# A change to a kernel

A Trainium2 kernel in Tile. Each change is traced through the code before it is run; then its result is given, and at the end why.

## The inputs

From the reference program:

~~~python
D_MODEL = 1024
BATCH = 1
SEQ = 512
DEPTH = 2
DEC_BATCH = 8
DEC_SEQ = 4
PAST_LEN = 4096
PAGE_SIZE = 128
N_META = 16
MIX_WIDTH = D_MODEL // 2
GLA_HEADS = 4
GLA_DV = MIX_WIDTH // GLA_HEADS
GLA_DK = GLA_DV // 2
GLA_GATE_RANK = 16
GLA_GATE_NORM = 16.0
GLA_CHUNK = 16
SSM_HEAD_DIM = 64
SSM_HEADS = MIX_WIDTH // SSM_HEAD_DIM
SSM_GROUPS = 2
SSM_STATE = 64
SSM_CONV = 4
SSM_CONV_DIM = MIX_WIDTH + 2 * SSM_GROUPS * SSM_STATE
SSM_CHUNK = 128
RET_HEADS = 4
RET_DV = MIX_WIDTH // RET_HEADS
RET_DK = RET_DV // 2
RET_CHUNK = 128
ROPE_BASE = 10000.0
D_FF = 4 * D_MODEL
ALPHA = (2 * DEPTH) ** 0.25
BETA = (8 * DEPTH) ** -0.25
N_BRANCH = 3
SPLIT_SIZES = (GLA_HEADS * GLA_DK, GLA_HEADS * GLA_DK, MIX_WIDTH, MIX_WIDTH, GLA_GATE_RANK,
               MIX_WIDTH, SSM_CONV_DIM, SSM_HEADS,
               RET_HEADS * RET_DK, RET_HEADS * RET_DK, MIX_WIDTH, MIX_WIDTH,
               N_BRANCH * D_MODEL)
D_IN_PROJ = sum(SPLIT_SIZES)
~~~

The reference program's inputs, by name, type and shape:

~~~text
x_prompt: float32 [1, 512, 1024]
x_sample: float32 [8, 4, 1024]
state_gla: float32 [2, 8, 4, 64, 128]
state_ssm: float32 [2, 8, 8, 64, 64]
state_conv: float32 [2, 8, 3, 768]
state_ret: float32 [2, 8, 4, 64, 128]
meta_tokens: float32 [16, 1024]
ln_in_w: float32 [1024]
ln_in_b: float32 [1024]
w_in: float32 [2, 1024, 7448]
w_gla_a2: float32 [2, 16, 256]
b_gla_a: float32 [2, 256]
w_gla_norm: float32 [2, 128]
conv_w: float32 [2, 4, 768]
conv_b: float32 [2, 768]
dt_bias: float32 [2, 8]
a_log: float32 [2, 8]
d_skip: float32 [2, 8]
w_ssm_norm: float32 [2, 512]
w_gla_out: float32 [2, 512, 1024]
w_ssm_out: float32 [2, 512, 1024]
w_ret_out: float32 [2, 512, 1024]
w_o: float32 [2, 1024, 1024]
ln1_w: float32 [2, 1024]
ln1_b: float32 [2, 1024]
w_ff1: float32 [2, 1024, 4096]
b_ff1: float32 [2, 4096]
w_ff2: float32 [2, 4096, 1024]
b_ff2: float32 [2, 1024]
ln2_w: float32 [2, 1024]
ln2_b: float32 [2, 1024]
~~~

## The kernel

This version passes the check below. Parts that the changes do not touch are left out, as marked.

~~~python
from contextlib import ExitStack
from itertools import cycle
import numpy as np
import concourse.bass as bass
import concourse.tile as tile
from concourse import mybir
from concourse._compat import with_exitstack
F32 = mybir.dt.float32
F32R = mybir.dt.float32r
I32 = mybir.dt.int32
U8 = mybir.dt.uint8
AF = mybir.ActivationFunctionType
ALU = mybir.AluOpType
AX = mybir.AxisListType
PSUM = bass.MemoryType.PSUM
D = 1024
DEPTH = 2
SEQ = 512
NB = 8
NS = 4
NMETA = 16
PAST = 4096
TP = NMETA + SEQ
T = TP + NB * NS
ALPHA = (2 * DEPTH) ** 0.25
KT = D // 128
HALF = NMETA + SEQ // 2
NRAW, NSPLIT, AHEAD = 3, 3, 2
FIRST, WHOLE_O, WHOLE_2 = 8, 3, 3
SOON = 3
WARM = 20, 12, 8
LN_RATES = 2.777, 2.777, 2.777, 2.777, 2.36
RATES = 0.702, 0.858, 0.628
GAP = {'ln0': 5.0, 'ln1': 0.2, 'ln2': 3.2, 'ln3': 1.0, 'lnk': 0.49, 'x0': 0.5, 'x1': 1.0, 'h0g': 0.84, 'h0r': 0.84, 'h1g': 1.5, 'h1r': 1.5, 'hcg': 0.72, 'hcr': 0.72, 'hsg': 2.1, 'hsr': 2.1, 'hug': 0.85, 'hur': 0.85, 'htg': 0.5, 'htr': 0.5, 'ga': 1.25, 'gg': 1.4, 'lv0': 1.0, 'lv1': 1.0, 'lv2': 1.0, 'lv3': 1.0, 'lv4': 1.0, 'lv5': 1.0, 'lv6': 2.5, 'lv7': 1.0, 'lv8': 1.0, 'dc0': 1.0, 'dc1': 3.0, 'rs0': 1.0, 'rs1': 1.0, 's0': 0.6, 's1': 0.8, 'sa': 1.0, 'sb': 0.7, 'sb0': 1.3, 'sc': 1.0, 't0': 2.25, 't1': 0.65, 'tj0': 0.42, 'tj1': 0.4, 't2': 1.6, 't3': 1.0, 'res': 3.0, 'y': 0.5, 'acc': 0.5, 'both': 0.5}
OFF_GQK, OFF_GV, OFF_GR, OFF_GA = 0, 512, 1024, 1536
OFF_Z, OFF_XBC, OFF_DT = 1552, 2064, 2832
OFF_RQK, OFF_RV, OFF_RG, OFF_GATE = 2840, 3352, 3864, 4376
def _const_tables():
# ... lines 39 to 55 left out
        for h2 in range(2):
# ... lines 57 to 68 left out
    for n, a in (("rd", rd), ("qd", qd), ("kd", kd), ("kdm", kdm), ("qds", qds), ("kds", kds), ("gp", gp), ("rds", rds), ("rdm", rdm)):
        c[n] = a.reshape(128, -1)
    tok, half = i % 32, i // 64
    c["bm"] = (tok[:, None] // 4 == np.arange(8)[None]) * 1.0
    c["bq"] = (tok[:, None] // 4 == 4 * half[:, None] + np.arange(4)[None]) * 1.0
    c["hm"] = (i[:, None] // 32 % 2 == np.arange(2)[None]) * 1.0
    perm = np.zeros((128, 64))
    for n in range(64):
        h, b, u = n // 32, n % 32 // 4, n % 4
        perm[32 * (b % 4) + 8 * (b // 4) + 4 * h + u, n] = 1
    c["perm"] = perm
    for name, m in (("mle4", b4 & (j[:, None] <= j[None])), ("mgt4", b4 & (j[:, None] > j[None])),
                    ("ms2", b4 & (j[:, None] // 2 < j[None] // 2))):
        c[name] = np.concatenate([m, m, m, m], 0)
    m8m = np.zeros((128, 16))
    m8m[0:16] = m8m[32:48] = c["m8"][0:16, 0:16]
    c["m8m"] = m8m
    off, cols, n = {}, [], 0
    for k, a in c.items():
        off[k] = (n, a.shape[1])
        n += a.shape[1]
        cols.append(a.astype(np.float32))
    pm = np.zeros((128, 9, 128), np.float32)
    for n, lv in enumerate((4, 2, 1)):
        pm[:, n] = (s // (2 * lv) == t // (2 * lv)) & (s // lv < t // lv)
    pm[:, 3] = s == t
    for n in range(4):
        pm[0:16, 4 + n, 0:16] = pm[32:48, 4 + n, 0:16] = pm[0:16, n, 0:16]
    pm[0:64, 8, 0:32] = np.tile(pm[0:32, 2, 0:32], (2, 1))
    pm[0:64, 8, 32:64] = np.tile(pm[0:32, 3, 0:32], (2, 1))
    inv = np.power(np.float32(10000.0), -(np.arange(32, dtype=np.float32) / np.float32(32))).astype(np.float32)
    pos = np.concatenate([np.arange(TP), np.tile(PAST + np.arange(NS), NB)]).astype(np.float32)
    ang = (pos[None, :] * inv[:, None]).astype(np.float32)
    cos, sin = np.cos(ang).astype(np.float32), np.sin(ang).astype(np.float32)
    rot = np.stack([np.tile(cos, (4, 1)), np.concatenate([-sin, sin, -sin, sin], 0)], 1)
    return {"consts": np.ascontiguousarray(np.concatenate(cols, 1)), "masks": pm,
            "rot": np.ascontiguousarray(rot.astype(np.float32))}, off
COFF = _const_tables()[1]
NCONST = sum(n for _, n in COFF.values())
_FEAT = {"gqk": (OFF_GQK, 4), "gv": (OFF_GV, 4), "gr": (OFF_GR, 4), "xbc": (OFF_XBC, 6), "z": (OFF_Z, 4),
         "rqk": (OFF_RQK, 4), "rv": (OFF_RV, 4), "rg": (OFF_RG, 4)}
UNITS = {}
for _l in range(DEPTH):
    _keys = [(_l, nm, i) for nm, (_, n) in _FEAT.items() for i in range(n)]
    for _br in range(3):
        for _m in range(4):
            _keys += [(_l, "gate", _br, 2 * _m), (_l, "gate", _br, 2 * _m + 1), (_l, "proj", _br, _m)]
    _keys += [(_l, "w_o", m) for m in range(8)]
    for _h in range(2):
        _keys += [(_l, "ff1", _h, m) for m in range(16)] + [(_l, "ff2", _h, m, k) for m in range(8) for k in range(2)]
    for _k in _keys:
        UNITS[_k] = len(UNITS)
_PARS = (("ln1_w", 8), ("ln1_b", 8), ("ln2_w", 8), ("ln2_b", 8), ("b_ff1", 32), ("b_ff2", 8), ("b_gla_a", 2),
         ("w_gla_norm", 1), ("conv_b", 6), ("w_ssm_norm", 4), ("conv_w", 24))
PCOL = {("ln_in_w", 0): 0, ("ln_in_b", 0): 8}
NPAR = 16
for _l in range(DEPTH):
    for _nm, _n in _PARS:
        PCOL[_nm, _l] = NPAR
        NPAR += _n
def _lay_out(inp):
    a = {k: np.asarray(v) for k, v in inp.items()}
    f = a["w_in"].dtype
    def cols(m, c0, n):
        return m[:, c0:c0 + n].reshape(-1, 128, n).transpose(1, 0, 2).reshape(128, -1)
    w = np.empty((len(UNITS), 128, 1024), f)
    outs = ("w_gla_out", "w_ssm_out", "w_ret_out")
    for key, u in UNITS.items():
        l, kind = key[:2]
        if kind in _FEAT:
            w[u] = cols(a["w_in"][l], _FEAT[kind][0] + 128 * key[2], 128)
        elif kind == "gate":
            w[u] = cols(a["w_in"][l], OFF_GATE + D * key[2] + 128 * key[3], 128)
        elif kind == "proj":
            w[u] = cols(a[outs[key[2]]][l], 256 * key[3], 256)
        elif kind == "w_o":
            w[u] = cols(a["w_o"][l], 128 * key[2], 128)
        elif kind == "ff1":
            w[u] = cols(a["w_ff1"][l], 2048 * key[2] + 128 * key[3], 128)
        else:
            r0 = 2048 * key[2] + 1024 * key[4]
            w[u] = cols(a["w_ff2"][l][r0:r0 + 1024], 128 * key[3], 128)
    adt = np.stack([np.concatenate([a["w_in"][l][:, OFF_GA:OFF_GA + 16], a["w_in"][l][:, OFF_DT:OFF_DT + 8]], 1)
                    .reshape(KT, 128, 24).transpose(1, 0, 2) for l in range(DEPTH)])
    tok = np.concatenate([a["meta_tokens"], a["x_prompt"][0], a["x_sample"].reshape(NB * NS, D)], 0)
    x = tok.T.reshape(KT, 128, T).transpose(1, 0, 2)
    par = [None] * NPAR
    for (nm, l), c in PCOL.items():
        v = a[nm] if nm.startswith("ln_in") else a[nm][l]
        for i, row in enumerate(v.reshape(-1, 128)):
            par[c + i] = row
    hpar = np.stack([a["dt_bias"], a["a_log"], a["d_skip"]])
    hist = np.zeros((DEPTH, 128, 6, 59), f)
    hist[..., 3:].reshape(DEPTH, 128, 6, NB, 7)[..., 0:3] = a["state_conv"].reshape(DEPTH, NB, 3, 6, 128).transpose(0, 4, 3, 1, 2)
    out = {"w": w, "adt": adt, "x": x, "par": np.stack(par, 1), "hpar": np.broadcast_to(hpar, (128,) + hpar.shape), "hist": hist,
           "a2": a["w_gla_a2"], "state_gla": a["state_gla"], "state_ssm": a["state_ssm"], "state_ret": a["state_ret"]}
    return {k: np.ascontiguousarray(v) for k, v in out.items()}
_OUTS = [("y", (128, KT, T - NMETA)), ("conv", (DEPTH, 128, 6, 59)), ("state_gla_prompt", (2, 1, 4, 64, 128)),
         ("state_gla_sample", (2, 8, 4, 64, 128)), ("state_ssm_prompt", (2, 1, 8, 64, 64)),
         ("state_ssm_sample", (2, 8, 8, 64, 64)), ("state_ret_prompt", (2, 1, 4, 64, 128)),
         ("state_ret_sample", (2, 8, 4, 64, 128))]
def _collect(r):
    y = r["y"].transpose(2, 1, 0).reshape(T - NMETA, D)
    cv = r["conv"].transpose(0, 3, 2, 1).reshape(DEPTH, 59, 768)
    cs = cv[:, 3:].reshape(DEPTH, NB, 7, 768)[:, :, 4:7]
    return (np.ascontiguousarray(y[:SEQ].reshape(1, SEQ, D)), np.ascontiguousarray(y[SEQ:].reshape(NB, NS, D)),
            r["state_gla_prompt"], r["state_gla_sample"], r["state_ssm_prompt"], r["state_ssm_sample"],
            np.ascontiguousarray(cv[:, None, 0:3]), np.ascontiguousarray(cs), r["state_ret_prompt"], r["state_ret_sample"])
def bc(ap, axis, n):
    u = ap.unsqueeze(axis)
    shape = list(u.shape)
    shape[axis] = n
    return u.to_broadcast(shape)
def sl(a, n=64):
    return slice(n * a, n * a + n)
class Background:
    def __init__(self):
        self.q = []
        self.soon = []
        self.credit = 0.0
        self.rate = 0.0
        self.wait = 0.0
    def add(self, gen):
        self.q.append(gen)
        return gen
    def one(self):
        while self.q:
            try:
                self.wait = next(self.q[0]) or 1.0
                return True
            except StopIteration:
                self.q.pop(0)
        self.wait = 0.0
        return False
    def flush(self):
        while self.soon:
            self.soon.pop(0)()
    def slot(self, weight):
        for _ in range(min(SOON, len(self.soon))):
            self.soon.pop(0)()
        self.credit += self.rate * weight
        while self.credit >= self.wait:
            self.credit -= self.wait
            if not self.one():
                self.credit = 0.0
                return
    def drain(self, gen=None):
        while self.q and (gen is None or gen in self.q):
            if not self.one():
                break
        self.flush()
        self.credit = 0.0
def together(a, b):
    live = [a, b]
    while live:
        for g in list(live):
            try:
                yield GAP["both"] * (next(g) or 1.0)
            except StopIteration:
                live.remove(g)
@with_exitstack
def decoder_step_kernel(ctx: ExitStack, tc: tile.TileContext, I, O):
    nc = tc.nc
    act, dve, pool, pe, sp = nc.scalar, nc.vector, nc.gpsimd, nc.tensor, nc.sync
    def mkpool(name, bufs=1, **k):
        return ctx.enter_context(tc.tile_pool(name=name, bufs=bufs, **k))
    cp = mkpool("const")
    big = mkpool("big")
    wp = mkpool("w", 2)
    tp = mkpool("tmp")
    ps = mkpool("ps", 3, space=PSUM)
    ctx.enter_context(tc.manual_schedule())
    def slab(tag, dt=F32, n=4):
        return big.tile([128, n, T], dt, tag=tag, name=tag)
    def T4(tag, shape, dt=F32, bufs=1):
        return tp.tile(shape, dt, tag=tag, name=tag, bufs=bufs)
    def dps():
        return ps.tile([128, 512], F32, tag="d", name="dps", bufs=3)
    def sps():
        return ps.tile([128, 2, 512], F32, tag="s", name="sps", bufs=1)
    def mps():
        return ps.tile([128, 512], F32, tag="m", name="mps", bufs=3)
    def mm(out, lhsT, rhs, start=True, stop=True):
        pe.matmul(out, lhsT=lhsT, rhs=rhs, start=start, stop=stop)
    def first_part(ap):
        return ap.base_partition() if callable(ap.base_partition) else ap.base_partition
    def transpose(out, in_):
        p, b = in_.shape[0], first_part(in_)
        if first_part(out):
            mm(out, in_, ident[b:b + p, b:b + p])
        else:
            pe.transpose(out, in_=in_, identity=ident[b:b + p, b:b + p])
    def tt(e, out, a, b, op):
        e.tensor_tensor(out=out, in0=a, in1=b, op=op)
    def ts(e, out, a, s1, op0, s2=None, op1=None):
        if op1 is None:
            e.tensor_scalar(out=out, in0=a, scalar1=s1, scalar2=None, op0=op0)
        else:
            e.tensor_scalar(out=out, in0=a, scalar1=s1, scalar2=s2, op0=op0, op1=op1)
    def stt(out, a, s, b, op0, op1):
        dve.scalar_tensor_tensor(out=out, in0=a, scalar=s, in1=b, op0=op0, op1=op1)
    def fn(out, in_, f, **k):
        act.activation(out=out, in_=in_, func=f, **k)
    M, A, S = ALU.mult, ALU.add, ALU.subtract
    XH = big.tile([128, KT, T], F32R, tag="XH", name="XH")
    XL = big.tile([128, KT, T], F32R, tag="XL", name="XL")
    X = slab("X", n=KT)
    ones = cp.tile([128, 128], F32, name="ones")
    dve.memset(ones, 1.0)
    mhalf = cp.tile([128, 10], F32, name="mhalf")
    dve.memset(mhalf, -0.5)
    full = ((0, HALF), (HALF, T - HALF))
    parcol = cp.tile([128, NPAR], F32, name="parcol")
    cst = cp.tile([128, NCONST], F32, name="cst")
    cmf = slab("xbc", n=6).rearrange("p k t -> p (k t)")[:, 0:1152].rearrange("p (n t) -> p n t", n=9)
    hpar = cp.tile([128, 3, 2, 8], F32, name="hpar")
    def warm(n):
        p = mps()
        for _ in range(n):
            mm(p[:, 0:128], ones, ones)
    def load_x(half):
        c0, n = full[half]
        for k in range(0, KT, 2):
            sp.dma_start(out=X[:, k:k + 2, c0:c0 + n], in_=I["x"][:, k:k + 2, c0:c0 + n])
    load_x(0)
    warm(WARM[0])
    sp.dma_start(out=cst[:, 0:128], in_=I["consts"][:, 0:128])
    sp.dma_start(out=parcol, in_=I["par"])
    def load_rest():
        load_x(1)
        sp.dma_start(out=cst[:, 128:], in_=I["consts"][:, 128:])
        sp.dma_start(out=cmf, in_=I["masks"])
        sp.dma_start(out=hpar, in_=I["hpar"])
    def C(name):
        o, n = COFF[name]
        return cst[:, o:o + n]
    def C2(name):
        return C(name).rearrange("p (a t) -> p a t", a=2)
    def par(nm, l, k=0, n=1):
        o = PCOL[nm, l] + k
        return parcol[:, o:o + n]
    ident, mle, mgt = C("ident"), C("mle"), C("mgt")
    cm8 = cp.tile([128, 9, 128], U8, name="cm8")
    mgt_r = cp.tile([128, 128], F32R, name="mgt_r")
    aneg, dsk = hpar[:, 1], hpar[:, 2]
    dsks = cp.tile([64, 2, 4], F32, name="dsks")
    S_h = cp.tile([128, 2, 128], F32, name="S_h")
    S_s = cp.tile([128, 4, 64], F32, name="S_s")
    def prepare():
        dve.tensor_copy(out=cm8, in_=cmf)
        for l in range(DEPTH):
            for nm, n in (("conv_w", 24), ("conv_b", 6), ("w_gla_norm", 1)):
                ts(dve, par(nm, l, 0, n), par(nm, l, 0, n), 0.5, M)
        fn(aneg, aneg, AF.Exp)
        ts(dve, aneg, aneg, -1.0, M)
        for g in range(2):
            dve.tensor_copy(out=dsks[sl(g, 32)], in_=dsk[sl(g, 32), :, 4 * g:4 * g + 4])
        fn(mgt_r, mgt, AF.Copy)
    def rsqrt(y, v):
        tt(pool, y, v, mhalf[0:v.shape[0], 0:v.shape[1]], ALU.pow)
    seq = []
    last_use = []
    place = []
    class Stream:
        def __init__(self):
            self.n_load = 0
            self.n_split = 0
            self.raw = {}
            self.out = {}
            self.held = {}
        def load(self, n):
            while self.n_load < min(n, len(seq)):
                key = seq[self.n_load]
                m, src = (KT * 24, I["adt"][key[0]].rearrange("p k c -> p (k c)")) if key[1] == "adt" else (1024, I["w"][UNITS[key]])
                raw = wp.tile([128, m], F32, tag="raw", name="raw", bufs=NRAW)
                sp.dma_start(out=raw, in_=src)
                self.raw[self.n_load] = raw
                self.n_load += 1
        def room(self, now):
            tag, since = place[self.n_split]
            held = self.held.setdefault(tag, [])
            n = NSPLIT if tag is None else 1
            if now < since or len(held) >= n and last_use[held[-n]] >= now:
                return False
            held.append(self.n_split)
            return True
        def ahead(self, now, most=1 << 30):
            most = min(len(seq), most, self.n_split + AHEAD)
            while self.n_split < most and self.room(now):
                self.load(self.n_split + 1)
                raw = self.raw.pop(self.n_split)
                m = raw.shape[1]
                tag = place[self.n_split][0]
                if seq[self.n_split][1] == "adt":
                    both = wp.tile([128, KT, 48], F32R, tag="wh", name="wh", bufs=NSPLIT)
                    wh, wl = both[:, :, 0:24], both[:, :, 24:48]
                    raw = raw.rearrange("p (k c) -> p k c", k=KT)
                elif tag in (0, 1):
                    cols = slice(T - 256 + 128 * tag, T - 128 + 128 * tag)
                    wh, wl = XH[:, :, cols], XL[:, :, cols]
                    raw = raw.rearrange("p (k c) -> p k c", k=KT)
                elif tag is None:
                    wh = wp.tile([128, m], F32R, tag="wh", name="wh", bufs=NSPLIT)
                    wl = wp.tile([128, m], F32R, tag="wl", name="wl", bufs=NSPLIT)
                else:
                    both = slab(tag, F32R).rearrange("p k t -> p (k t)")
                    wh, wl = both[:, 0:m], both[:, m:2 * m]
                fn(wh, raw, AF.Copy)
                tt(dve, wl, raw, wh.bitcast(F32), S)
                self.out[self.n_split] = (wh, wl) if seq[self.n_split][1] != "adt" else (both.rearrange("p k c -> p (k c)"),)
                self.n_split += 1
                self.load(self.n_split + NRAW - 1)
    bg = Background()
    plan = []
    def item(keys, emit, again=None, where=((None, 0),)):
        idx = again or list(range(len(seq), len(seq) + len(keys)))
        if not again:
            seq.extend(keys)
            last_use.extend([0] * len(keys))
            place.extend(where)
        for i in idx:
            last_use[i] = len(plan)
        plan.append((idx, emit))
        return idx
    def ctl(f):
        plan.append(([], f))
    def twice(lst, between, side=1, tags=(), since=0):
# ... lines 396 to 399 left out
        for h in range(2):
            order = list(range(n)) if h == 0 else list(range(old, n)) + list(range(old))
            while order:
                now = [order.pop(0) for _ in range(min(side, n) if len(order) == n else 1)]
                emits = [lst[i][1] for i in now]
                def emit(ws, emits=emits, h=h):
                    live = [e([w], (h,)) for e, w in zip(emits, ws)]
                    beside[0] = len(live) > 1
                    while live:
                        for g in list(live):
                            try:
                                next(g)
                            except StopIteration:
                                live.remove(g)
                    beside[0] = False
                    yield
                again = [idx[i] for i in now] if h and now[0] >= old else None
                idx.update(zip(now, item([k for i in now for k in lst[i][0]], emit, again, () if again else [next(places) for _ in now])))
            between(h)
    def tiles(lst, first=0, tags=(), since=0):
        if first:
            twice(lst[:first], lambda h: h or ctl(bg.drain), side=2, tags=tags, since=since)
        for keys, emit in lst[first:]:
            item(keys, lambda ws, emit=emit: emit(ws, (0, 1)))
    beside = [False]
    def dense(ws, nk, c, xh, xl, spl, halves, evac, m=128, two=None):
# ... lines 426 to 434 left out
        for h in halves:
            c0, n = spl[h]
            begin, end = two is None or h not in two, two is None or h in two
            p = dps() if begin else two[h]
            for i in range(4):
# ... lines 440 to 452 left out
    def x_dense(ws, spl, halves, evac, m=128):
        return dense(ws, KT, 0, lambda k: XH[:, k], lambda k: XL[:, k], spl, halves, evac, m)
    flip = [0]
    def copy_any(out, in_, scale=None):
        flip[0] ^= 1
        if flip[0]:
            fn(out, in_, AF.Copy, scale=1.0 if scale is None else scale)
        elif scale is None:
            dve.tensor_copy(out=out, in_=in_)
        else:
            ts(dve, out, in_, scale, M)
    def th():
        return T4("th", [128, 288], bufs=2)
    def silu2(out, p):
        n = p.shape[-1]
        t = th()[:, 0:n]
        fn(t, p, AF.Tanh, scale=0.5)
        stt(out, t, 1.0, p, A, M)
    def norm_gen(sums, c0, n, wn, bn, l, last=False, alone=False, first=False):
        cols = slice(c0, c0 + n)
        nc_ = (n + 127) // 128
        at = lambda c: min(128 * c, n - 128)
# ... lines 475 to 493 left out
        yield GAP["ln2"]
        pb = (dps() if first or alone else mps())[:, 0:n], sps()[:, 0, 0:n]
        for i in range(2):
            for c in range(nc_):
                mm(pb[i][:, 128 * c:min(128 * c + 128, n)], st[:, i, c:c + 1].to_broadcast([128, 128]), ident[:, 128 * c - at(c):128])
        if first:
            warm(WARM[2])
        rsb = T4("yt", [128, 288])[:, 0:n]
        fn(rsb, pb[0], AF.Copy)
        yield GAP["ln3"]
        shifts = {}
        for s in range(KT + 2):
            if s < KT:
                xk, k = X[:, s, cols], s
                shifts[k] = mps()[:, 0:n]
                fn(shifts[k], pb[1], AF.Identity, scale=par(wn, l, k), bias=par(bn, l, k))
                if alone and k % 3 == 0 or first and k % 2 == 0:
                    tt(dve, xk, xk, pb[0], M)
                else:
                    tt(pool, xk, xk, rsb, M)
            k = s - 1
            if 0 <= k < KT:
                xk = X[:, k, cols]
                stt(xk, xk, par(wn, l, k), shifts.pop(k), M, A)
                m = 2 if alone else 4
                if not last:
                    fn(XH[:, k, cols], xk, AF.Copy)
                elif k % m == m - 1:
                    (sp, act)[not alone and k // m].dma_start(out=O["y"][:, k - m + 1:k + 1, c0 - NMETA:c0 - NMETA + n], in_=X[:, k - m + 1:k + 1, cols])
            k = s - 2
            if 0 <= k and not last:
                tt(dve, XL[:, k, cols], X[:, k, cols], XH[:, k, cols].bitcast(F32), S)
            yield GAP["lnk"]
        norming[0] = False
    def x_norm(c0, n, e1, e2):
        s1, s2, q = (slab(g)[:, :, 0:n] for g in ("r", "z", "Q1"))
        for i in range(0, KT, 2):
            x = X[:, i:i + 2, c0:c0 + n]
            o = q[:, i % 4:i % 4 + 2] if i else s2[:, 0:2]
            fn(o, x, AF.Square)
            if i:
                tt(e1, s1[:, 0:2], s1[:, 0:2] if i > 2 else X[:, 0:2, c0:c0 + n], x, A)
                tt(e2, s2[:, 0:2], s2[:, 0:2], o, A)
                yield GAP["x0"]
        plain = [s1[:, 0], s1[:, 1]]
        if c0:
            tt(e1, s1[:, 0], s1[:, 0], s1[:, 1], A)
            plain.pop()
        tt(e2, s2[:, 0], s2[:, 0], s2[:, 1], A)
        yield GAP["x1"]
        yield from norm_gen((plain, (s2[:, 0],)), c0, n, "ln_in_w", "ln_in_b", 0, first=c0 == 0)
    norming = [False]
    class Acc:
        def __init__(self, half, n, apart):
            self.a = [T4(g, [128, 288])[:, 0:n] for g in (("kt", "qh"), ("sm", "xt"))[half]]
            self.sums, self.full = [[a] for a in self.a], False
            self.apart, self.made, self.late = apart, 0, []
        def add(self, xo):
            self.made += 1
            if norming[0]:
                self.late.append(xo)
            else:
                self.take(xo, pool, self.apart and self.made == KT)
        def rest(self):
            while self.late:
                self.take(self.late.pop(0), dve, False)
                yield GAP["acc"]
        def take(self, xo, e, apart):
            n = xo.shape[-1]
            q = th()[:, 0:n] if apart or self.full else self.a[1]
            fn(q, xo, AF.Square)
            if apart:
                for s, a in zip(self.sums, (xo, q)):
                    s.append(a)
            elif self.full:
                tt(e, self.a[0], self.a[0], xo, A)
                tt(e, self.a[1], self.a[1], q, A)
            else:
                e.tensor_copy(out=self.a[0], in_=xo)
                self.full = True
    def row_scales(ss, eps, dim):
        v, r = (T4(g, [128, 10])[0:ss.shape[0], 0:ss.shape[1]] for g in ("fv", "fr"))
        return r, [lambda: ts(dve, v, ss, 1.0 / dim, M, eps, A), lambda: rsqrt(r, v)]
    def sample_rows(tag, q):
        a = T4(tag, [128, 4, 2, 32])
        pool.memset(a, 0.0)
        for h in range(2):
            dve.tensor_copy(out=a[sl(h), :, :, 4 * h:4 * h + 4], in_=q[sl(h), TP:T].rearrange("p (i b t) -> p b i t", i=2, t=4))
        a = a.rearrange("p b i c -> p (b i c)")
        return lambda b, i: a[:, 64 * b + 24 * i:64 * b + 24 * i + 32]
    def by_rows(a, h):
        return a.rearrange("p (b r) -> p b r", b=4)[:, :, 0:16].rearrange("p b (i c) -> p i b c", i=2)[:, :, :, 4 * h:4 * h + 4]
    def by_batch(a):
        return a.rearrange("p (i b t) -> p i b t", i=2, t=4)
    def heads_gen(hp, v, QS, KH, att, attm, atts, decay, decay_s, l, nm, y, yscal):
        meta_o = l == 0
        S0 = []
        for i in range(2):
            S0.append(T4("S1", [128, 4, 128], bufs=2))
            sp.dma_start(out=S0[i], in_=I["state_" + nm][l, 4 * i:4 * i + 4, 2 * hp:2 * hp + 2].rearrange("b h k v -> (h k) b v"))
        St = S_h[:, hp]
        p = mps()
        for r in range(4):
            mm(p[sl(r, 32), 0:128], v[:, 2 * hp + r % 2, TP:T], ident)
        for r in range(4):
            mm(p[sl(r, 32), 128:256], KH[:, TP:T], ident)
        for h2 in range(2):
            mm(p[sl(h2, 32), 256:384], v[:, 2 * hp + h2, 0:32], ident)
        for h2 in range(2):
            mm(p[sl(h2, 32), 384:512], KH[:, 0:32], ident)
        vkm = T4("vh", [64, 256])
        vs = T4("kt", [128, 128])
        ktb = T4("qh", [128, 128])
        fn(vkm, p[0:64, 256:512], AF.Copy)
        fn(vs, p[:, 0:128], AF.Copy)
        tt(dve, ktb.rearrange("p (h k) -> p h k", h=2), p[:, 128:256].rearrange("p (h k) -> p h k", h=2), bc(C("hm"), 2, 64), M)
        qsb = sample_rows("yt", QS)
        yield GAP["h0" + nm[0]]
        def turned(c):
            c0 = NMETA + 128 * c
            p = mps()
            for h2 in range(2):
                transpose(p[:, sl(h2, 128)], v[:, 2 * hp + h2, c0:c0 + 128])
            transpose(p[:, 256:384], KH[:, c0:c0 + 128])
            return p
        def tokens(p):
            vk = T4("xt", [128, 384])
            fn(vk, p[:, 0:384], AF.Copy)
            return vk
        vk = tokens(turned(0))
        if meta_o:
            pm = mps()
        p = mps()
        for h2 in range(2):
            q = slice(32 * h2, 32 * h2 + NMETA)
            if meta_o:
                mm(pm[q, 0:128], attm[q], vkm[q, 0:128])
            mm(p[sl(h2), 0:128], vkm[q, 128 + 64 * h2:192 + 64 * h2], vkm[q, 0:128])
        dve.tensor_copy(out=St, in_=p[:, 0:128])
        ss = T4("gss", [128, 10])
        dve.memset(ss, 1.0)
        if meta_o:
            om = T4("sm", [48, 128])
            pool.memset(om, 0.0)
            for h2 in range(2):
                q = slice(32 * h2, 32 * h2 + NMETA)
                fn(om[q], pm[q, 0:128], AF.Copy)
                sq = T4("sq", [128, 256])
                tt(pool, sq[q, 0:128], om[q], om[q], M)
                dve.tensor_reduce(out=ss[q, 8:9], in_=sq[q, 0:128], axis=AX.X, op=A)
        yield GAP["h1" + nm[0]]
        for c in range(4):
            c0 = NMETA + 128 * c
            pt = turned(c + 1) if c < 3 else None
            po = mps(), mps()
            for h2 in range(2):
                mm(po[h2][:, 0:128], att[:, h2, c], vk[:, sl(h2, 128)], start=True, stop=False)
            for h2 in range(2):
                mm(po[h2][:, 0:128], QS[sl(h2), c0:c0 + 128], St[sl(h2)], start=False, stop=True)
            p = po[1][:, 128:256]
            for h2 in range(2):
                mm(p[sl(h2)], vk[:, 256 + 64 * h2:320 + 64 * h2], vk[:, sl(h2, 128)])
            stt(St, St, decay(c), p, M, A)
            for h2 in range(2):
                fn(att[:, h2, c], po[h2][:, 0:128], AF.Copy)
            sq = T4("sq", [128, 256])
            s3 = sq.rearrange("p (a d) -> p a d", a=2)
            tt(pool, s3, att[:, :, c], att[:, :, c], M)
            dve.tensor_reduce(out=ss[:, 2 * c:2 * c + 2], in_=s3, axis=AX.X, op=A)
            if c < 3:
                vk = tokens(pt)
            yield GAP["hc" + nm[0]]
        sp.dma_start(out=O[f"state_{nm}_prompt"][l, 0, 2 * hp:2 * hp + 2].rearrange("h k v -> (h k) v"), in_=St)
        po = mps()
        mm(po[:, 0:128], atts, vs[0:64], start=True, stop=False)
        for i in range(2):
            for b in range(4):
                mm(po[sl(b, 32), 0:128], qsb(b, i), S0[i][:, b], start=False, stop=(i == 1))
        o = T4("om", [128, 128])
        fn(o, po[:, 0:128], AF.Copy)
        sq = T4("sq", [128, 256])
        tt(pool, sq[:, 0:128], o, o, M)
        dve.tensor_reduce(out=ss[:, 9:10], in_=sq[:, 0:128], axis=AX.X, op=A)
        vm = T4("v", [128, 4, 128])
        tt(pool, vm, bc(vs, 1, 4), bc(C("bq"), 2, 128), M)
        r, steps = row_scales(ss, 1e-6, 128)
        bg.soon += steps
        for c in range(4):
            bg.soon.append(lambda c=c: tt((dve, pool)[c % 2], att[:, :, c], att[:, :, c], bc(r[:, 2 * c:2 * c + 2], 2, 128), M))
        def small_rows():
            ts(dve, o, o, r[:, 9:10], M)
            if meta_o:
                for h2 in range(2):
                    q = slice(32 * h2, 32 * h2 + NMETA)
                    ts(dve, om[q], om[q], r[q, 8:9], M)
        bg.soon.append(small_rows)
        yield GAP["hs" + nm[0]]
        pu = mps(), mps()
        for i in range(2):
            mm(pu[i], ktb[sl(i)], vm[sl(i)].rearrange("p b d -> p (b d)"))
        for i in range(2):
            pv, s0 = pu[i].rearrange("p (b d) -> p b d", b=4), S0[i]
            if decay_s is None:
                stt(s0, s0, C2("gp")[:, hp, 1:2], pv, M, A)
            else:
                for b in range(4):
                    stt(s0[:, b], s0[:, b], decay_s(4 * i + b), pv[:, b], M, A)
            sp.dma_start(out=O[f"state_{nm}_sample"][l, 4 * i:4 * i + 4, 2 * hp:2 * hp + 2].rearrange("b h k v -> (h k) b v"), in_=s0)
        bg.flush()
        p = mps()
        mm(p[:, 0:64], o, C("perm"))
        if meta_o:
            transpose(p[:, 64:112], om)
        yh = y[:, 2 * hp:2 * hp + 2]
        stt(yh[:, :, TP:T], p[:, 0:64].rearrange("p (h t) -> p h t", h=2), yscal, yh[:, :, TP:T], M, M)
        if meta_o:
            stt(yh[:, :, 0:NMETA], p[:, 64:128].rearrange("p (h t) -> p h t", h=2)[:, :, 0:NMETA], yscal, yh[:, :, 0:NMETA], M, M)
        yield GAP["hu" + nm[0]]
        for h2 in range(2):
            p = mps()
            for c in range(4):
                transpose(p[:, sl(c, 128)], att[:, h2, c])
            yc = y[:, 2 * hp + h2, NMETA:TP]
            stt(yc, p, yscal, yc, M, M)
            yield GAP["ht" + nm[0]]
    def gla(l, B):
        qk, v, y, adt = (B[n] for n in ("gqk", "gv", "r", "adt"))
        a2 = B["a2"]
        Xt = slab("X", n=KT)
        Gs, Dt = (Xt[:, 0], Xt[:, 1]), Xt[:, 2]
        Xa, Xb, Xc, QS, KH = (Xt[:, i] for i in range(3, 8))
        rm = T4("t4a", [128, T])
        pool.memset(rm, 1.0)
        pool.memset(rm[:, 0:1], 0.0)
        pool.memset(rm[:, NMETA:TP].rearrange("p (c t) -> p c t", t=128)[:, :, 0:1], 0.0)
        pool.memset(rm[:, TP:T].rearrange("p (c t) -> p c t", t=4)[:, :, 0:1], 0.0)
        tmp = (Xa, Xb)
        mn = (Xc, KH)
        for hp in range(2):
            p = sps()
            for i in range(2):
                mm(p[:, i, 0:280], a2[:, sl(hp, 128)], adt[:, 280 * i:280 * i + 280])
            pv = p[:, :, 0:280]
            b = par("b_gla_a", l, hp)
            two = lambda a: a.rearrange("p (a n) -> p a n", a=2)
            fn(two(tmp[hp]), pv, AF.Abs, bias=b)
            ts(dve, two(mn[hp]), pv, b, A, 0.0, ALU.min)
            yield GAP["ga"]
        yield from ssd_tokens(l, B)
        for hp in range(2):
            fn(tmp[hp], tmp[hp], AF.Exp, scale=-1.0)
        for hp in range(2):
            fn(tmp[hp], tmp[hp], AF.Ln, bias=1.0)
            tt(dve, mn[hp], mn[hp], tmp[hp], S)
            dve.tensor_tensor_scan(out=Gs[hp], data0=rm, data1=mn[hp], initial=0.0, op0=M, op1=A)
        yield GAP["gg"]
        meta_o = l == 0
        def levels(hp, out):
            q, k, G = qk[:, hp], qk[:, 2 + hp], Gs[hp]
            def level(m, Xo):
                lo, hi = (NMETA, TP) if m > 8 else (0, TP) if m > 2 else (0, T)
                bw = lambda a: a[:, lo:hi].rearrange("p (c t) -> p c t", t=2 * m)
                r = bc(bw(G)[:, :, m - 1], 2, m)
                tt(dve, bw(Dt)[:, :, 0:m], r, bw(G)[:, :, 0:m], S)
                tt(dve, bw(Dt)[:, :, m:2 * m], bw(G)[:, :, m:2 * m], r, S)
                fn(Dt[:, lo:hi], Dt[:, lo:hi], AF.Exp, scale=1.0 / 16)
                tt(dve, bw(Xo)[:, :, 0:m], bw(Dt)[:, :, 0:m], bw(k)[:, :, 0:m], M)
                tt(pool, bw(Xo)[:, :, m:2 * m], bw(Dt)[:, :, m:2 * m], bw(q)[:, :, m:2 * m], M)
            att = T4(("t4a", "t4b")[hp], [128, 2, 4, 128])
            att8 = att.rearrange("p a c t -> p (a c) t")
            attm = T4("attm", [48, NMETA], bufs=2)
            atts = T4("atts", [64, 128], bufs=2)
            pool.memset(atts, 0.0)
            out.update(att=att, attm=attm, atts=atts)
            def body(Xs, Xt, p):
                for c in range(4):
                    for h2 in range(2):
                        c0 = NMETA + 128 * c
                        mm(p[:, h2, sl(c, 128)], Xs[sl(h2), c0:c0 + 128], Xt[sl(h2), c0:c0 + 128])
            def blocks(m, Xm, p):
                for c in range(4):
                    for s0 in range(0, 128, 2 * m):
                        for h2 in range(2):
                            a, b = NMETA + 128 * c + s0, NMETA + 128 * c + s0 + m
                            mm(p[s0:s0 + m, h2, 128 * c + s0 + m:128 * c + s0 + 2 * m], Xm[sl(h2), a:b], Xm[sl(h2), b:b + m])
            def small(Xs, Xt, n):
                samp = n >= 2
                if not (meta_o or samp):
                    return
                p = mps()
                for h2 in range(2):
                    r = sl(h2)
                    if meta_o:
                        mm(p[32 * h2:32 * h2 + NMETA, 0:NMETA], Xs[r, 0:NMETA], Xt[r, 0:NMETA])
                    if samp:
                        mm(p[sl(h2, 32), 32:64], Xs[r, TP:T], Xt[r, TP:T])
                for h2 in range(2):
                    if meta_o:
                        u = slice(32 * h2, 32 * h2 + NMETA)
                        if n == 0:
                            tt(dve, attm[u], p[u, 0:NMETA], C("m8m")[u], M)
                        else:
                            dve.copy_predicated(out=attm[u], mask=cm8[u, 3 + n, 0:NMETA], data=p[u, 0:NMETA])
                    if samp:
                        u = sl(h2, 32)
                        o, ps_ = by_rows(atts[u], h2), by_batch(p[u, 32:64])
                        if n == 2:
                            tt(dve, o, ps_, by_batch(C("ms2")[u]), M)
                        else:
                            dve.copy_predicated(out=o, mask=by_batch(cm8[u, 8, sl(n - 3, 32)]), data=ps_)
            def merge(n, p):
                dve.copy_predicated(out=att8, mask=bc(cm8[:, n], 1, 8), data=p.rearrange("p a (c t) -> p (a c) t", c=4))
            level(8, Xa)
            level(16, Xb)
            yield GAP["lv0"]
            level(32, Xc)
            p = sps()
# ... lines 811 to 859 left out
        def heads(hp, o, ege):
            return heads_gen(hp, v, QS, KH, o["att"], o["attm"], o["atts"], lambda c: ege[:, c:c + 1],
                             lambda b: ege[:, 4 + b:5 + b], l, "gla", y, par("w_gla_norm", l))
        o0, o1 = {}, {}
        yield from levels(0, o0)
        while "gv made" not in B:
            yield
        e0 = decays(0)
# ... lines 868 to 908 left out
        def heads(hp, o):
            return heads_gen(hp, v, qk[:, hp], qk[:, 2 + hp], o["att"], o["attm"], o["atts"],
                             lambda c: gp[:, hp, 0:1], None, l, "ret", y, 0.5)
# ... lines 912 to 925 left out
        x, e, zz, w, dtt, at = (T4("dt" + g, [128, 6, 8]) for g in "xezwta")
# ... lines 927 to 935 left out
        x, e, zz, w, dtt, at = B["dt"]
# ... lines 937 to 959 left out
    def ssd(l, B):
        xbc, z = B["xbc"], B["z"]
        dtt, at, ah, al = yield from ssd_steps(l, B)
# ... lines 963 to 968 left out
        EG, EGT = T4("eg", [128, 2, 4, 8]), T4("egt", [128, 4, 4])
# ... lines 970 to 974 left out
        EM = T4("em", [NMETA, 8])
# ... lines 976 to 980 left out
        EGS = T4("egs", [128, 2, 4])
# ... lines 982 to 987 left out
        EGB = T4("egb", [128, 4, 8])
# ... lines 989 to 991 left out
        def steps(nt, ci, g):
            if g == 0:
                r0 = T4("t4b", [128, 2, 4, 128], F32R)
                rr = r0[:, 0], r0[:, 1]
            else:
                rr = [T4("S1", [128, 4, 128], F32R, bufs=2) for _ in range(2)]
            for i, a in enumerate((ah, al)):
                tt((dve, pool)[i], rr[i][0:nt, :, 0:nt], bc(mle[0:nt, 0:nt], 1, 4), bc(a.bitcast(F32)[0:nt, ci, 4 * g:4 * g + 4], 2, nt), M)
            return rr
        def last(cols, nt, yt):
            bg.flush()
            p = mps()
            for i in range(4):
                transpose(p[:, 128 * i:128 * i + nt], yt[0:nt, sl(i, 128)])
            tt(dve, z[:, :, cols], p.rearrange("p (i t) -> p i t", i=4)[:, :, 0:nt], bc(par("w_ssm_norm", l, 0, 4), 2, nt), M)
        def scores(cols, nt, ps_):
            for g, p in enumerate(ps_):
                mm(p[0:nt, 0:nt], xbc[sl(g), 4, cols], xbc[sl(g), 5, cols])
        def causal(nt, ps_):
            sm = T4("sm", [128, 2, 128])
            for g, p in enumerate(ps_):
                tt(dve, sm[0:nt, g, 0:nt], p[0:nt, 0:nt], mle[0:nt, 0:nt], M)
            return sm
# ... lines 1015 to 1018 left out
        for c, (c0, nt, ci) in enumerate(chunks):
            do_o = c > 0 or meta_o
            cols = slice(c0, c0 + nt)
            p = mps()
# ... lines 1023 to 1034 left out
            if do_o:
# ... lines 1036 to 1040 left out
                E = T4("t4a", [128, 2, 4, 128])
                fn(E[0:nt, :, :, 0:nt], pl[0:nt, :, 0:4 * nt].rearrange("p g (h t) -> p g h t", h=4), AF.Exp)
                yield GAP["sa"]
                if prev:
                    last(*prev)
                if not sms:
                    first_ = mps(), mps()
                    scores(cols, nt, first_)
                    sms.append(causal(nt, first_))
                sm = sms.pop()
                for g in range(2):
                    tt((dve, pool)[g], E[0:nt, g, :, 0:nt], E[0:nt, g, :, 0:nt], bc(sm[0:nt, g, 0:nt], 1, 4), M)
                if ci < 3 or c == 0:
                    rr = [steps(128, chunks[c + 1][2], g) for g in range(2)]
                yield GAP["sb"]
# ... lines 1056 to 1058 left out
            def out_of(h0):
                for h in range(h0, h0 + 4):
                    mm(po[0:nt, sl(h)], E[0:nt, h // 4, h % 4, 0:nt], vv[0:nt, sl(h)])
            if do_o:
                pz = mps()
                for i in range(4):
                    transpose(pz[0:nt, sl(i, 128)], z[:, i, cols])
                po = mps()
                out_of(0)
                out_of(4)
# ... lines 1069 to 1087 left out
            if do_o:
                tt(dve, yt[0:nt], yt[0:nt] if c else xd[0:nt], po[0:nt], A)
                if c:
                    tt(pool, yt, yt, xd, A)
# ... lines 1092 to 1111 left out
        def load_s0(j):
            s0 = T4("craw", [128, 8, 64]) if j == 2 else T4("S1", [128, 8, 64], bufs=2)
            for g in range(2):
                sp.dma_start(out=s0[sl(g)], in_=I["state_ssm"][l, :, 4 * g + j].rearrange("b n p -> n b p"))
            return s0
# ... lines 1117 to 1144 left out
        E = T4("om", [64, 4, 32])
# ... lines 1146 to 1149 left out
        yield GAP["t1"]
        po = mps()
        for g in range(2):
            r = sl(g, 32)
            for j in range(4):
                mm(po[r, sl(j)], E[r, j], vv[r, sl(j)])
        yt, xd = T4("yt", [64, 256]), T4("sq", [64, 256])
        tt(pool, h4(xd), h4(xs[0:64]), bc(dsks[:, l], 2, 64), M)
        tt(dve, yt, xd, po[0:64, 0:256], A)
        t4a = T4("t4a", [128, 2, 4, 64])
        def masked(j):
            vm = t4a[:, j % 2]
            tt(pool, vm, bc(vh[:, sl(j)], 1, 4), bc(C("bq"), 2, 64), M)
            return vm
# ... lines 1164 to 1210 left out
        def __init__(self, l, xbc):
            self.l, self.xbc = l, xbc
            self.cvs = T4("cvs", [128, 6, 59])
            sp.dma_start(out=self.cvs, in_=I["hist"][l])
        def evac(self, i, p, h, c0, n):
            if h == 0:
                self.raw = T4("craw", [128, 587])
                pool.memset(self.raw[:, 0:3], 0.0)
                self.samp = self.raw[:, 531:587].rearrange("p (b j) -> p b j", j=7)
                pool.tensor_copy(out=self.samp[:, :, 0:3], in_=self.cvs[:, i, 3:59].rearrange("p (b j) -> p b j", j=7)[:, :, 0:3])
                fn(self.raw[:, 3:3 + n], p, AF.Copy)
            else:
                fn(self.raw[:, 3 + c0:3 + TP], p[:, 0:TP - c0], AF.Copy)
                fn(self.samp[:, :, 3:7], p[:, TP - c0:T - c0].rearrange("p (b t) -> p b t", t=4), AF.Copy)
                self.finish(i)
# ... lines 1226 to 1245 left out
    def layer(l):
        B = {}
        part = full if l == 0 else ((NMETA, HALF - NMETA), (HALF, T - HALF))
        tail = part if l < DEPTH - 1 else ((NMETA, T - HALF), (NMETA + T - HALF, HALF - NMETA))
        def feat(nm, evac, spl):
            return [([(l, nm, t)], lambda ws, hs, t=t: x_dense(ws, spl, hs, lambda p, h, c0, n: evac(t, p, h, c0, n)))
                    for t in range(_FEAT[nm][1])]
        def alloc(nm, tag, **k):
            ctl(lambda: B.__setitem__(nm, slab(tag, **k)))
        def copy_to(nm, scale=lambda t: None):
            return lambda t, p, h, c0, n: copy_any(B[nm][:, t, c0:c0 + n], p, scale(t))
        def silu_to(nm):
            return lambda t, p, h, c0, n: silu2(B[nm][:, t, c0:c0 + n], p)
# ... lines 1259 to 1261 left out
        def small_inputs():
            B["adt"], B["a2"] = T4("craw", [48, T]), T4("v", [48, 256])
            pool.memset(B["a2"], 0.0)
            for r in (0, 24):
                sp.dma_start(out=B["a2"][r:r + 16], in_=I["a2"][l])
        ctl(small_inputs)
        def emit_adt(ws, hs):
            return x_dense(ws, full, hs, lambda p, h, c0, n: copy_any(B["adt"][:, c0:c0 + n], p), m=48)
        tiles(feat("gqk", copy_to("gqk", lambda t: 0.125 if t < 2 else None), full) + [([(l, "adt")], emit_adt), gv[0]], first=6)
        alloc("r", "r")
        def split_y(br, nm):
            while br and ("used", br - 1) not in B:
                yield
            B["YH"], B["YL"] = slab("gqk", F32R), slab("gv", F32R)
            for c0, n in part:
                for i in range(4):
                    y, hi, lo = (a[:, i, c0:c0 + n] for a in (B[nm], B["YH"], B["YL"]))
                    fn(hi, y, AF.Copy)
                    tt(dve, lo, y, hi.bitcast(F32), S)
                    if i % 2:
                        yield GAP["y"]
        def start_gla():
            if l == 0:
                prepare()
            bg.add(gla(l, B))
            B["split", 0] = bg.add(split_y(0, "r"))
            bg.rate = RATES[0]
# ... lines 1289 to 1310 left out
                def rest():
                    tt(dve, x, x, B["rot"][:, 0], M)
                    tt(pool, sw, sw, B["rot"][:, 1], M)
                    tt(dve, x, x, sw, A)
                late.append(rest)
        def rot_load():
            B["rot"] = T4("gt", [128, 2, T])
            sp.dma_start(out=B["rot"], in_=I["rot"])
# ... lines 1319 to 1325 left out
        for br in range(3):
            def begin(br=br):
                bg.drain(B["split", 0] if br == 0 else None)
                if br == 0:
                    B["X"] = slab("X", n=KT)
                    B["g"] = slab("r")
                if br == 1:
                    bg.add(ret(l, B["rqk"], B["rv"], B["g"]))
                    bg.add(split_y(2, "g"))
                if br == 2:
                    B["MH"] = [slab("Q1", F32R), slab("Q2", F32R)]
                    B["ML"] = [slab("z", F32R), slab("xbc", F32R, n=6)]
                bg.rate = (*RATES[1:], 0.0)[br]
            for m2 in range(4):
                gt = {}
                for j in range(2):
                    def emit_gate(ws, hs, j=j, gt=gt):
                        def ev(p, h, c0, n):
                            if not gt:
                                gt["t"] = T4("gt", [128, 2, T])
                            fn(gt["t"][:, j, c0:c0 + n], p, AF.Tanh, scale=0.5)
                        return x_dense(ws, part, hs, ev)
# ... lines 1348 to 1374 left out
        def sums_begin(half, last):
            B["acc", half] = Acc(half, (part, tail)[last][half][1], half and last)
        def norm_of(half, wn, bn, last):
            c0, n = (part, tail)[last][half]
            bg.drain()
            bg.drain(bg.add(B["acc", half].rest()))
            bg.add(norm_gen(B["acc", half].sums, c0, n, wn, bn, l, last, half and last))
            if not half:
                bg.add(B["acc", 1].rest())
            bg.rate = LN_RATES[2 * (wn == "ln2_w") + half + 1]
        def by_halves(tile_of, whole, wn, bn, tags=(), last=False):
            since = len(plan)
            ctl(lambda: [sums_begin(h, last) for h in range(2)])
            tiles([i for m in range(whole) for i in tile_of(m)])
            twice([i for m in range(whole, 8) for i in tile_of(m)], lambda h: ctl(lambda: norm_of(h, wn, bn, last)), tags=tags, since=since)
        def w_o_tile(m):
            def emit(ws, hs):
                def ev(p, h, c0, n):
                    xo = B["X"][:, m, c0:c0 + n]
                    stt(xo, xo, ALPHA, p, M, A)
                    B["acc", h].add(xo)
                return dense(ws, KT, 0, lambda k: B["MH"][k // 4][:, k % 4], lambda k: B["ML"][k // 4][:, k % 4], part, hs, ev)
            return [([(l, "w_o", m)], emit)]
        def new_x():
            nonlocal X
            X = B["X"]
            while sums_back:
                sums_back.pop(0)()
# ... lines 1403 to 1406 left out
        def residual():
            for k in range(KT):
                x = X[:, k, part[0][0]:]
                ts(dve, x, x, ALPHA, M, par("b_ff2", l, k), A)
                yield GAP["res"]
        for hf in range(2):
            def hidden(tags, n0, n1):
                parts = [s[:, i] for t in tags for s, n in [(T4(t, [128, 2, T], F32R), 2) if t == "gt" else
                         (slab(t, F32R, n=6), 6) if t == "xbc" else (slab(t, F32R), 4)] for i in range(n)]
                for i, k in enumerate(("hh", "hl")):
                    B.setdefault(k, {}).update(zip(range(n0, n1), parts[i::2]))
            n0 = FIRST
            ctl(lambda: hidden(("z", "Q1", "Q2", "xbc", "gt"), 0, 10))
            def ff1(m, hf=hf):
                def emit(ws, hs):
                    def ev(p, h, c0, n):
                        t = th()[:, 0:n]
                        fn(t, p, AF.Relu, bias=par("b_ff1", l, 16 * hf + m))
                        hh, hl = B["hh"][m][:, c0:c0 + n], B["hl"][m][:, c0:c0 + n]
                        fn(hh, t, AF.Square)
                        sq = T4("S1", [128, 288], bufs=2)[:, 0:n]
                        tt(pool, sq, t, t, M)
                        tt(dve, hl, sq, hh.bitcast(F32), S)
                    return x_dense(ws, part, hs, ev)
                return [(l, "ff1", hf, m)], emit
# ... lines 1432 to 1440 left out
            def ff2(m, hf=hf):
                two = {}
                def part_of(u):
                    def emit(ws, hs):
                        def ev(p, h, c0, n):
                            xo = B["X"][:, m, c0:c0 + n]
                            tt(dve, xo, xo, p, A)
                            if hf:
                                B["acc", h].add(xo)
                        return dense(ws, KT, 0, lambda k: B["hh"][8 * u + k], lambda k: B["hl"][8 * u + k], tail, hs, ev, two=two)
                    return [(l, "ff2", hf, m, u)], emit
                return [part_of(u) for u in range(2)]
# ... lines 1453 to 1461 left out
    for _ in range(7):
        next(first)
    load_rest()
    ws.ahead(0, 2)
# ... lines 1466 to 1476 left out
def kernel(**inputs):
# ... lines 1478 to 1481 left out
    feed, I, O = {}, {}, {}
    for name, a in arrays.items():
        feed[f"in_{name}"] = a
        I[name] = nc.dram_tensor(f"in_{name}", a.shape, mybir.dt.from_np(a.dtype), kind="ExternalInput").ap()
    for name, shape in _OUTS:
        O[name] = nc.dram_tensor(f"out_{name}", shape, F32, kind="ExternalOutput").ap()
# ... lines 1488 to 1492 left out
~~~

## The check

Each version is built for the chip and then run in the instruction-level simulator with its race detector on. The run must end, and the outputs must be finite and agree with the reference within bounds. A version can fail by a data race, a semaphore race, a deadlock, NaN or inf, wrong values, a read of memory that it has not written, or a refusal by the build. The simulator fills memory that was never written with NaN and refuses most reads of bytes that still belong to an earlier tile. Tile gives a tile its slot at its first write; tiles of one tag take their slots in the order in which the code first writes them, while other ready work may be reordered; a deadlock over slots is found when the kernel is built.

## Change 1, to the kernel above

~~~diff
--- before.py
+++ after.py
@@ -221,11 +221,14 @@
 def together(a, b):
     live = [a, b]
     while live:
+        gap = 0.0
         for g in list(live):
             try:
-                yield GAP["both"] * (next(g) or 1.0)
+                gap += GAP["both"] * (next(g) or 1.0)
             except StopIteration:
                 live.remove(g)
+        if gap:
+            yield gap
 @with_exitstack
 def decoder_step_kernel(ctx: ExitStack, tc: tile.TileContext, I, O):
     nc = tc.nc
@@ -648,11 +651,11 @@
             po = mps(), mps()
             for h2 in range(2):
                 mm(po[h2][:, 0:128], att[:, h2, c], vk[:, sl(h2, 128)], start=True, stop=False)
+            p = mps()[:, 0:128]
+            for h2 in range(2):
+                mm(p[sl(h2)], vk[:, 256 + 64 * h2:320 + 64 * h2], vk[:, sl(h2, 128)])
             for h2 in range(2):
                 mm(po[h2][:, 0:128], QS[sl(h2), c0:c0 + 128], St[sl(h2)], start=False, stop=True)
-            p = po[1][:, 128:256]
-            for h2 in range(2):
-                mm(p[sl(h2)], vk[:, 256 + 64 * h2:320 + 64 * h2], vk[:, sl(h2, 128)])
             stt(St, St, decay(c), p, M, A)
             for h2 in range(2):
                 fn(att[:, h2, c], po[h2][:, 0:128], AF.Copy)
~~~

### Trace

1. The hunks in order.
 - Hunk 1, `together`: one `yield` per round, carrying the sum of both gaps, in place of one `yield` per generator. It touches only how emission interleaves; no buffer.
 - Hunk 2, chunk loop of `heads_gen`: `p` was `po[1][:, 128:256]`, the second quarter of an existing bank. It is now `mps()[:, 0:128]`, a new tile of PSUM tag "m". Its two matmuls move from after the `QS`·`St` matmuls to between the `att` and the `QS`·`St` matmuls.

2. Hunk 1. With two live generators giving gaps g0 and g1, a round formerly yielded 0.5·g0 and then 0.5·g1; now it emits both and yields the sum. When one ends, `live.remove(g)` runs and the other's gap is yielded alone. When both end in one round, `gap` is 0.0, nothing is yielded and the loop exits. `next(g) or 1.0` keeps each term positive, so a live round always yields. The order a, b, a, b is kept; dense work simply no longer enters between the two. Where `together` is called is left out. The printed code shows no lost or repeated step.

3. Hunk 2, operands. `p[sl(h2)]` is [64,128] at partition 0 or 64, from lhsT `vk[:, 256+64*h2:320+64*h2]` ([128,64]) and rhs `vk[:, sl(h2, 128)]` ([128,128]). The shapes are the old ones; 128 fp32 fit one bank. `stt(St, St, decay(c), p, M, A)` has one PSUM tensor input, which is legal.

4. Does moving these matmuls between the halves of an accumulation disturb `po`? The Trainium skill's PSUM page says that a `first_mm` matmul clears the written bits of its bank in the quadrants it writes. `p` is its own tile and a live tile has its own bank, so the open groups in `po[0]` and `po[1]` keep their bits. The numbers are unharmed. The old `St` is still read by the `QS` matmuls before `stt` replaces it, since `stt` is emitted after them.

5. Bank count. `ps` holds "d" with 3 one-bank tiles, "s" with one two-bank tile and "m" with 3: 3 + 2 + 3 = 8 banks. The sum is unchanged, and tag "m" has exactly 3 slots.

6. Tag "m" at c = 0. `vk = tokens(turned(0))` and the meta and state tiles have been read before the loop. Then:
 - `pt = turned(1)`: its transposes write it; slot 1. Its only reader is `tokens(pt)` at the end of the trip.
 - `po[0]`, first written by `att[:, 0, 0]` times `vk`: slot 2.
 - `po[1]`, likewise: slot 3.
 - `p`, first written by the moved matmuls: a fourth tile.
 In the old code the fourth did not exist; three live tiles filled three slots exactly.

7. Can one of the three be released before `p` is written?
 - `po[0]` and `po[1]` end at `fn(att[:, h2, c], po[h2][:, 0:128], AF.Copy)`. That read needs the `QS`·`St` matmuls with `stop=True`, which are now issued after `p`'s matmuls on the same tensor queue.
 - `pt` ends at the copy in `tokens(pt)`, which writes a new `T4("xt", [128, 384])`. Tag "xt" has one buffer, so that write waits for the old `vk` to be released. The last readers of the old `vk` are `p`'s own matmuls.

8. Both ways lead back to `p`. Through `po`: `p` waits for a slot, the slot waits for the evacuation, the evacuation waits for the `QS` matmuls, and those stand behind `p` on the tensor queue. Through `pt`: `p` waits for `tokens(pt)`, which waits for the old `vk`, which waits for `p`. The second cycle holds on data and slots alone.

9. Could reordering break the first cycle? If the `QS` matmuls were taken ahead of the blocked `p` matmuls, `po` could be copied out and freed. They have no data dependence on `p`. However, the kernel enters `tc.manual_schedule()`, which points to emission order being kept. That escape is unlikely but not excluded by a printed line.

10. Other trips. c = 1 and c = 2 repeat c = 0, since `pt = turned(c + 1)`. At c = 3, `pt` is None, so `po[0]`, `po[1]` and `p` take three slots and fit. The first trip already blocks, for both the "gla" and "ret" heads, and no `yield` inside a trip changes the count.

11. Weighing. `together` and the arithmetic hold. The slot demand of four in a tag of three is met at the first chunk of the first head and does not depend on run-time timing. The forecast is a deadlock over PSUM slots, found when the kernel is built; the only doubt is a scheduler that lifts the `QS` matmuls forward.

Verdict before the run: it deadlocks (chance of passing: 5 in 100).

### Result

The version deadlocked.

~~~text
DeadlockException: Deadlock detected!
Tile raw_2138 (needed by I-2139, InstDMACopy from kernel.py::347) is waiting for a slot of tag 'raw' (without tag= or offset=, a tile's tag is its name) of pool 'w' (bufs=3); all of that tag's slots are held by raw_1752, raw_1855, raw_2034.
Tile mps_1980 (needed by I-1981, InstMatmult from kernel.py::255) is waiting for a slot of tag 'm' of pool 'ps' (bufs=3); all of that tag's slots are held by mps_1972, mps_1976, mps_1977.
If the tiles on a line above must be live at the same time, raise bufs= for their tag or give some of them another tag.
  line 1491, in kernel: with tile.TileContext(nc) as tc:
~~~

## Trying a fix

Steps 6 to 8 found this fault: mps_1972 is `pt`, mps_1976 and mps_1977 are `po`, and mps_1980 is `p`, whose first matmul is I-1981. The line for raw_2138 is likely a consequence. Transposing into `pt` after the `po` copies leaves three simultaneous tiles.

~~~diff
--- before.py
+++ after.py
@@ -648,5 +648,4 @@
         for c in range(4):
             c0 = NMETA + 128 * c
-            pt = turned(c + 1) if c < 3 else None
             po = mps(), mps()
             for h2 in range(2):
@@ -660,4 +659,5 @@
             for h2 in range(2):
                 fn(att[:, h2, c], po[h2][:, 0:128], AF.Copy)
+            pt = turned(c + 1) if c < 3 else None
             sq = T4("sq", [128, 256])
             s3 = sq.rearrange("p (a d) -> p a d", a=2)
~~~

`po[0]`, `po[1]` and `p` fill tag "m". `pt` then waits only for readers already emitted, none of which needs `pt`; `tokens(pt)` waits for old `vk` readers also emitted before it. No `yield` separates these lines, so demand across generators is not raised above the passing version. `p` keeps its own bank and early matmuls. The remaining risk is a slot or timing effect in left-out lines, which weighs little. Chance of passing: 93 in 100.

The patched version passed the check.

The run confirms that trips c = 0 to 2 build with `pt` first written after the `po` copies, and that the values agree; the patched version was not run on a chip. It does not test hunk 1 alone, nor prove the raw line a consequence. The patch cures the fault. It gives up the early transposes into `pt`, which now wait for a slot. Raising `bufs` for "m" is no alternative, as all eight banks are taken.

## Why change 1 failed

The deciding rule is that a tile's first write waits for a slot of its tag, and that a slot comes free only after its holder's last use. The first half stands in the check's text; the message, which names three holders of the `bufs=3` slots in `mps()`, bears out the second. Before the change `p` was `po[1][:, 128:256]`, a slice of a tile already live, so it asked for no slot of its own.

On a chip. The build stops while the instructions are being ordered, so no program exists and nothing reaches a chip.

The trace in hindsight. Steps 6 to 8 decided it. The recount agrees: 3 + 2 + 3 = 8 banks, and 1 + 2 + 1 = 4 tiles against 3 slots in trips c = 0 to 2. The doubt in step 9, that the `QS` matmuls might be lifted ahead, is settled by the result: the build stopped, so they did not rescue it. Step 2 could not see where `together` is called; the patch leaves its new form alone, and the patched version passed with it. The trace did not foresee the `raw` line.

To carry over. When a change adds a fresh tile to a tag, as here in place of a slice of a live tile, count the tiles live at its first write against `bufs`. If there are more tiles than slots, check whether the release of every holder depends on something that waits for that write or is kept behind it on its queue; one holder that can be released without it is enough.
